# A change to a kernel

A Trainium2 kernel in raw Bass. Each change is traced through the code before it is run; then its result is given, and at the end why.

## The inputs

From the reference program:

~~~python
D_MODEL = 2048
BATCH = 1
SEQ = 256
DEPTH = 1
N_BRANCH = 4
BRANCH_W = D_MODEL // N_BRANCH
NSA_HEADS = 8
NSA_KV_GROUPS = 2
NSA_HEAD_DIM = BRANCH_W // NSA_HEADS
CMP_LEN = 32
CMP_STRIDE = 16
SLC_BLOCK = 64
SLC_TOP_N = 16
WIN = 512
Q_BLOCK = 128
S5_GROUP = 16
S5_GROUPS = BRANCH_W // S5_GROUP
S5_STATE = 64
POOL_WINDOWS = (2, 4, 8, 16)
POOL_GROUPS = len(POOL_WINDOWS)
POOL_GROUP = BRANCH_W // POOL_GROUPS
RET_HEADS = 4
RET_HEAD_DIM = BRANCH_W // RET_HEADS
RET_CHUNK = 128
D_FF = 4 * D_MODEL
PLE_DIM = 256
NORM_EPS = 1e-6
NEG_INF = -1e30
FORCE_BONUS = 1e4
NSA_Q_COLS = NSA_HEADS * NSA_HEAD_DIM
NSA_KV_COLS = 6 * NSA_KV_GROUPS * NSA_HEAD_DIM
NSA_GATE_COLS = 3 * NSA_HEADS
SPLIT_SIZES = (NSA_Q_COLS, NSA_KV_COLS, NSA_GATE_COLS, BRANCH_W, BRANCH_W,
               BRANCH_W, BRANCH_W, BRANCH_W, BRANCH_W, N_BRANCH * D_MODEL)
IN_COLS = sum(SPLIT_SIZES)
kernel_name = "hybrid_nsa_s5_pool_retention_block"
~~~

The reference program's inputs, by name, type and shape:

~~~text
x: float32 [1, 256, 2048]
p: float32 [1, 1, 256, 256]
g_mix: float32 [1, 2048]
w_in: float32 [1, 2048, 12568]
w_cmp_k: float32 [1, 32, 64, 64]
w_cmp_v: float32 [1, 32, 64, 64]
s5_a_re: float32 [1, 32, 64]
s5_a_im: float32 [1, 32, 64]
s5_log_dt: float32 [1, 32]
s5_b_re: float32 [1, 32, 64, 16]
s5_b_im: float32 [1, 32, 64, 16]
s5_c_re: float32 [1, 32, 16, 64]
s5_c_im: float32 [1, 32, 16, 64]
s5_d: float32 [1, 512]
s5_w_glu: float32 [1, 512, 1024]
pool_w: float32 [1, 4, 128, 128]
pool_scale: float32 [1, 512]
w_branch: float32 [1, 4, 512, 2048]
w_out: float32 [1, 2048, 2048]
g_mlp: float32 [1, 2048]
w_mlp_up: float32 [1, 2048, 8192]
w_mlp_down: float32 [1, 8192, 2048]
w_ple_gate: float32 [1, 2048, 2048]
w_ple_proj: float32 [1, 256, 2048]
g_final: float32 [2048]
~~~

## The kernel

This version passes the check below. Parts that the changes do not touch are left out, as marked.

~~~python
import math
from contextlib import ExitStack
import numpy as np
import concourse.bass as bass
from concourse import mybir
F32 = mybir.dt.float32
F32R = mybir.dt.float32r
ALU = mybir.AluOpType
ACT = mybir.ActivationFunctionType
AX_X = mybir.AxisListType.X
P = 128
D = 2048
S = 256
TT = S // P
KT = D // P
CW = 512
TK = 2
NCH = D // CW
TPU = KT // TK
BW = D // 4
NH, NG, DH = 8, 2, 64
R = NH // NG
NCMP = (S - 32) // 16 + 1
CP = 32
RH, RD = 4, 128
SG, SN, SC = 32, 64, 16
ST = SG * SN // P
TH = P
EPS = 1e-6
NEG = -1e30
# ... lines 31 to 39 stand in the diff
RK0 = RQ0 + BW
RV0 = RK0 + BW
RG0 = RV0 + BW
ZS = RG0 + BW
NZ = -(-ZS // CW)
ZLAST = ZS - (NZ - 1) * CW
U_MG = NZ
U_GP = U_MG + 4 * NCH
# ... lines 48 to 60 left out
TP_RET, TP_GLU, TP_M = 0, 1, 2
TP_H = TP_M + NCH
TP_FF = TP_H + NCH
TP_P = TP_FF + NFG * NCH
X_LOADS = [(0, TPU - 1), (1, 1)]
X_SQUARES = [(0, TPU - 1), (1, 2)]
X_SCALED = 4
RING = 4
# ... lines 69 to 75 stand in the diff
A_U5 = A_RS[-1] + 1
A_RQUAD = A_U5 + 2
A_S5 = [A_RQUAD + 2 + 7 * n + (11 if n >= 4 else 0) for n in range(8)]
A_END = 4 * NCH * TPU
def hybrid_layer(nc, a, out):
    ctx = ExitStack()
    with ctx:
        offset = [-(-nc.sbuf_base // 32) * 32]
        names = [0]
        def at(off, shape, dt=F32):
            names[0] += 1
            return nc.alloc_sbuf_tensor_at(f"sb{names[0]}", [P, *shape], dt, offset=off).ap()
        def size(shape):
            return 4 * int(np.prod(shape))
        class Region:
            def __init__(self, off, nbytes):
                self.off, self.end = off, off + nbytes
            def __call__(self, *shape, dt=F32):
                off, self.off = self.off, -(-(self.off + size(shape)) // 32) * 32
                assert self.off <= self.end, (self.off, self.end)
                return at(off, shape, dt)
# ... lines 97 to 100 left out
        KB = 1024
        always = Region(*region(54 * KB))
        ra = region(32 * KB)
        rb = region(32 * KB)
        rc = region(ZS * 2 * 4)
# ... lines 106 to 109 left out
        ident = always(P)
        g_mix = always(KT)
        g_mlp = always(KT)
# ... lines 113 to 120 left out
        u_hi, u_lo = r(KT, S, dt=F32R), r(KT, S, dt=F32R)
        r = Region(*ra)
        v_hi, v_lo = r(KT, S, dt=F32R), r(KT, S, dt=F32R)
        r = Region(*rb)
        o_hi, o_lo = r(KT, S, dt=F32R), r(KT, S, dt=F32R)
        r = Region(*rb)
        f_hi, f_lo = r(KT, S, dt=F32R), r(KT, S, dt=F32R)
        r = Region(*rc)
        z = r(TT, ZS)
        r = Region(*rc)
        m_hi, m_lo = r(KT, S, dt=F32R), r(KT, S, dt=F32R)
        r = Region(*rd)
        xin = r(TT, D)
        xt = r(KT, S)
# ... lines 135 to 142 left out
        w_cmp = m(32, P)
        kv_ct = m(NG, S)
        m = Region(rd[0], 8 * KB)
        rot = m(2, TT, P)
        rtmp = m(BW)
        m = Region(mix_at, mix_end - mix_at)
        band = m(4, 2, S)
        w_pool = m(4, P)
        pool_s = m(4)
# ... lines 152 to 163 stand in the diff
        cmask = m(2, TT, CP)
        tri = m(P)
        prob = m(2, 6 * P)
        prob_t = m(2, 6 * P)
        stat = m(NH, 16)
        cstat = m(4, TT, NH)
        m = Region(mix_at, mix_end - mix_at)
        decay = m(RH, 3 * P)
# ... lines 172 to 180 left out
        rot_c = [at(rb[0] + size((4, S)), [8, TH]), m(8, TH)]
        rot_s = [at(rb[0] + size((KT + 4, S)), [8, TH]), m(8, TH)]
# ... lines 183 to 185 left out
        top = (mix_end - size((2, 4, P))) // 32 * 32
        assert m.off <= top
        s5_b = [s5_b0, at(top, [2, 4, P])]
# ... lines 189 to 194 left out
        junk = at(rd[0], [D])
# ... lines 196 to 200 left out
        h = at(gates_off, [TT, D])
        pgate = at(rb[0], [4, TT * CW])
        g_fin = at(rc[0], [D])
        psum = [ctx.enter_context(nc.psum_tensor(f"ps{i}", [P, 2 * CW], F32)) for i in range(4)]
        acc = psum[:2]
        aux = psum[2:]
# ... lines 207 to 225 left out
        cmp_in = sem("cmp_in")
# ... lines 227 to 240 left out
        out_act = sem("out_act")
        out_sem = sem("out_stored")
        ssq_done = sem("ssq_done")
        var_done = sem("var_done")
        std_done = sem("std_done")
        rstd_done = sem("rstd_done")
        pt_hi = sem("pt_hi")
        pt_lo = sem("pt_lo")
# ... lines 249 to 255 stand in the diff
            "s5_dt s5_arg s5_exp s5_th s5_sin u5_tr u5_sb bu_done bu_used sh_done c_done y5_done y5_gelu y5_hi y5_lo "
            "glu_done sq_done merged_done").split()}
        C = CW
        def cols(w, r0, c0, width=C):
            rows = slice(r0, r0 + TK * P) if isinstance(r0, int) else bass.ds(r0, TK * P)
            cs = slice(c0, c0 + width) if isinstance(c0, int) else bass.ds(c0, width)
            return w[rows, cs].rearrange("(k p) n -> p k n", p=P)
        def load_tile(sp, u, j, src, width=C):
# ... lines 264 to 266 left out
            sp.dma_start(raw[:, s, :].rearrange("p (k n) -> p k n", k=TK)[:, :, 0:width], src)\
                .then_inc(raw_in[s], 16)
        def split_hi(act, u, j):
# ... lines 270 to 274 left out
            act.activation(whi[:, j % RING, :], raw[:, j % RING, :], ACT.Copy).then_inc(hi_done, 1)
# ... lines 276 to 281 left out
        def products(pe, u, j, g, par, x_hi, x_lo, kt, first, last, width=C):
            if first:
# ... lines 284 to 287 left out
            for k in range(TK):
                w_h = whi[:, s, k * C:k * C + width]
                w_l = wlo[:, s, k * C:k * C + width]
                for tt in range(TT):
                    o = acc[par][:, tt * C:tt * C + width]
                    xh = x_hi[:, kt + k, tt * P:(tt + 1) * P]
                    xl = x_lo[:, kt + k, tt * P:(tt + 1) * P]
                    pe.matmul(o, xh, w_h, start=first and k == 0, stop=False)
                    pe.matmul(o, xh, w_l, start=False, stop=False)
                    mm = pe.matmul(o, xl, w_h, start=False, stop=last and k == TK - 1)
            mm.then_inc(tile_used, 1)
        def group_ready(eng, u, j):
            eng.wait_ge(tile_used, u * TPU + (j + 1))
        def quad_in(pe, n, par, src):
            if not isinstance(n, int) or n >= 2:
                pe.wait_ge(tp_lo, n - 1)
            for k in range(4):
                for tt in range(TT):
                    mm = pe.transpose(aux[par][:, k * S + tt * P:k * S + (tt + 1) * P], src(k, tt), ident[:, :])
            mm.then_inc(tp_in, 1)
        def quad_hi(act, n, par, dst, scale=None):
            act.wait_ge(tp_in, n + 1)
            if scale is None:
                act.activation(dst.rearrange("p k t -> p (k t)"), aux[par][:, :], ACT.Copy).then_inc(tp_hi, 1)
                return
            for k in range(4):
                i = act.activation(dst[:, k, :], aux[par][:, k * S:(k + 1) * S], ACT.Copy, scale=scale[:, k:k + 1])
            i.then_inc(tp_hi, 1)
        def quad_lo(v, n, par, dst, hi, scale=None):
            v.wait_ge(tp_hi, n + 1)
            if scale is None:
# ... lines 319 to 321 left out
            for k in range(4):
                i = v.scalar_tensor_tensor(out=dst[:, k, :], in0=aux[par][:, k * S:(k + 1) * S],
                                           scalar=scale[:, k:k + 1], in1=hi[:, k, :].bitcast(F32),
# ... lines 325 to 330 left out
            def until(n):
                while at_tile[0] < min(n, A_END):
                    step(at_tile[0])
                    at_tile[0] += 1
# ... lines 335 to 338 left out
        def _(sp):
            sp.dma_start(g_mix[:, :], a["g_mix"]).then_inc(g_in, 16)
            for i in range(NZ):
# ... lines 342 to 350 left out
                if i == 1:
                    sp.dma_start(s5p[:, :, :], a["s5p"]).then_inc(const_in, 16)
                    sp.dma_start(ident[:, :], a["ident"]).then_inc(const_in, 16)
                    sp.dma_start(g_mlp[:, :], a["g_mlp"]).then_inc(const_in, 16)
                    sp.dma_start(s5_d[:, :], a["s5_d"]).then_inc(const_in, 16)
                    sp.dma_start(p_raw[:, :, :], a["pt"].rearrange("(k p) t -> p k t", p=P)).then_inc(p_in, 16)
                if i == 3:
# ... lines 358 to 363 stand in the diff
                if i == 5:
                    sp.dma_start(w_pool[:, :, :], a["w_pool"].rearrange("g c d -> c g d")).then_inc(pool_in, 16)
            def gate_tile(t):
                i, j = t // TPU, t % TPU
                load_tile(sp, U_MG + i, j, cols(a["w_in"], j * TK * P, ZS + (i % 4) * D + (i // 4) * C))
                if j == LOADED and i:
                    gate_store(i - 1)
# ... lines 371 to 374 left out
            until(A_QTR + LOADED)
            sp.wait_ge(sg["pool_lo"], 1)
            sp.wait_ge(sg["cmp_sum"], 1)
            sp.dma_start(cmask[:, :, :, :], a["cmask"]).then_inc(mask_in, 16)
            sp.dma_start(tri[:, :], a["tri"]).then_inc(mask_in, 16)
# ... lines 380 to 393 left out
            for j in range(TPU):
                if j < 4:
                    src = cols(a["w_glu"], (j % 2) * TK * P, (1 - j // 2) * C)
                else:
                    src = cols(a["w_pp"], 0, (j - 4) * C)
                load_tile(sp, U_GP, j, src)
# ... lines 400 to 439 left out
        def _(pe):
# ... lines 441 to 459 left out
            until(A_BAND)
# ... lines 461 to 463 left out
            for g in range(4):
                pe.matmul(aux[0][:, g * S:(g + 1) * S], z[:, 0, PL0 + g * P:PL0 + (g + 1) * P],
                          band[:, g, 0, :], start=True, stop=False)
                mm = pe.matmul(aux[0][:, g * S + P:(g + 1) * S], z[:, 1, PL0 + g * P:PL0 + (g + 1) * P],
                               band[:, g, 1, P:S], start=False, stop=True)
            mm.then_inc(sg["pool_band"], 1)
            for g in range(NG):
                for tt in range(TT):
                    mm = pe.transpose(aux[1][:, g * S + tt * P:g * S + (tt + 1) * P],
                                      z[:, tt, KV0 + g * P:KV0 + (g + 1) * P], ident[:, :])
            mm.then_inc(sg["cmp_tr"], 1)
            until(A_POOL)
            pe.wait_ge(sg["pool_copied"], 1)
# ... lines 477 to 531 stand in the diff
            for g in range(NG):
                for tt in range(TT):
                    o = (g * TT + tt) * P
                    mm = pe.transpose(aux[1][:, o:o + P], pc[:, tt, g * R:(g + 1) * R, :], ident[:, :])
            mm.then_inc(sg["pc_tr"], 1)
            for hd in range(NH):
                until(A_HEAD[hd] + 3)
                pe.wait_ge(sg["sc_scaled"], hd + 1)
                if hd == 0:
                    pe.wait_ge(sg["pc_sb"], 1)
                if hd >= 1:
                    pe.wait_ge(sg["pt_sb"], 2 * hd)
                blocks = [(i, b) for i in range(2) for b in range(3)]
# ... lines 545 to 572 stand in the diff
            for k in range(4):
                for tt in range(TT):
                    mm = pe.transpose(aux[0][:, k * S + tt * P:k * S + (tt + 1) * P],
                                      z[:, tt, RQ0 + k * P:RQ0 + (k + 1) * P], ident[:, :])
            mm.then_inc(sg["rq_tr"], 1)
            for k in range(4):
                for tt in range(TT):
                    mm = pe.transpose(aux[1][:, k * S + tt * P:k * S + (tt + 1) * P],
                                      z[:, tt, RK0 + k * P:RK0 + (k + 1) * P], ident[:, :])
            mm.then_inc(sg["rk_tr"], 1)
# ... lines 583 to 607 left out
            for k in range(4):
                for tt in range(TT):
                    mm = pe.transpose(aux[0][:, k * S + tt * P:k * S + (tt + 1) * P],
                                      z[:, tt, S50 + k * P:S50 + (k + 1) * P], ident[:, :])
            mm.then_inc(sg["u5_tr"], 1)
# ... lines 613 to 617 left out
            def s5_inputs(n):
# ... lines 619 to 623 left out
                for i in range(4):
                    for im in range(2):
                        o = im * C + i * P
                        mm = pe.matmul(aux[0][:, o:o + P], s5_b[q % 2][:, im, i, :], u5_t[:, q, hf * P:(hf + 1) * P],
                                       start=True, stop=True)
                mm.then_inc(sg["bu_done"], 1)
            def s5_outputs(n):
# ... lines 631 to 637 left out
                for i in range(4):
                    o = aux[1][32 * i:32 * i + 32, (q % 2) * C + hf * P:(q % 2) * C + (hf + 1) * P]
                    pe.matmul(o, s5_c[:, 0, 4 * q + i, :], vr[:, i, :], start=True, stop=False)
                    mm = pe.matmul(o, s5_c[:, 1, 4 * q + i, :], vi[:, i, :], start=False, stop=True)
                mm.then_inc(sg["c_done"], 1)
# ... lines 643 to 683 left out
            def mlp_group(g, first, final):
                for n in range(2 * NCH):
                    up = n < NCH
                    for j in range(TPU):
                        if first and n == 0 and j in (0, TPU - 2):
# ... lines 689 to 693 left out
                        if first and n == 0 and j == 3:
# ... lines 695 to 715 left out
        def _(act):
            act.wait_ge(zeros_done, 1)
            act.activation(rstd[:, 0, 0:1], z[:, 0, 0:1], ACT.Copy)
            act.wait_ge(g_in, 16)
            def x_high(j):
                act.wait_ge(xt_in[j], 16)
                for k in range(TK * j, TK * (j + 1)):
                    i = act.activation(u_hi[:, k, :], xt[:, k, :], ACT.Copy, scale=g_mix[:, k:k + 1])
                i.then_inc(x_hi, 1)
            def leave(i):
                group_ready(act, i, TPU - 1)
                width = C if i < NZ - 1 else ZLAST
                act.activation(z[:, 0, i * C:i * C + width], acc[i % 2][:, 0:width], ACT.Copy,
                               scale=rstd[:, 0, 0:1]).then_inc(grp_free, 1)
# ... lines 730 to 732 left out
            for i in range(NZ):
# ... lines 734 to 748 left out
                if i == 2:
                    act.wait_ge(const_in, 64)
                    act.activation(small[:, 0, :], s5p[:, 2, :], ACT.Exp).then_inc(sg["s5_dt"], 1)
                if i == 3:
                    act.wait_ge(sg["s5_arg"], 1)
                    act.activation(small[:, 2, :], small[:, 1, :], ACT.Exp).then_inc(sg["s5_exp"], 1)
# ... lines 755 to 758 left out
            def gate_tile(t):
                i, j = t // TPU, t % TPU
                split_hi(act, U_MG + i, j + AHEAD)
                if j == TPU - 1:
# ... lines 763 to 765 left out
                    for tt in range(TT):
                        act.activation(gstage[:, i % 2, tt * C:(tt + 1) * C],
                                       acc[(G_MG + i) % 2][:, tt * C:(tt + 1) * C],
                                       ACT.Sigmoid, scale=rstd[:, 0, tt:tt + 1]).then_inc(grp_free, 1)
            until = interleaved(gate_tile)
            until(A_BAND)
            act.wait_ge(sg["pool_band"], 1)
            act.activation(pool_t[:, :, :].rearrange("p g t -> p (g t)"), aux[0][:, :], ACT.Copy)\
                .then_inc(sg["pool_copied"], 1)
            until(A_POOL)
            act.wait_ge(sg["pool_mixed"], 1)
# ... lines 777 to 791 stand in the diff
            for hd in range(NH):
                until(A_HEAD[hd] + 1)
                act.wait_ge(sg["sc_max"], hd + 1)
# ... lines 795 to 811 stand in the diff
                    act.wait_ge(sg["nsa_lo"], hd // 4 + 1)
            until(A_RTR)
            act.wait_ge(sg["rq_tr"], 1)
            act.activation(rq_t[:, :, :].rearrange("p k t -> p (k t)"), aux[0][:, :], ACT.Copy).then_inc(sg["rq_sb"], 1)
            act.wait_ge(sg["rk_tr"], 1)
            act.activation(rk_t[:, :, :].rearrange("p k t -> p (k t)"), aux[1][:, :], ACT.Copy).then_inc(sg["rk_sb"], 1)
            until(A_RTR + 1)
            act.activation(rgate[:, :, :], z[:, :, RG0:RG0 + BW], ACT.Silu).then_inc(sg["rgate_done"], 1)
# ... lines 820 to 834 left out
            act.activation(u5_t[:, :, :].rearrange("p k t -> p (k t)"), aux[0][:, :], ACT.Copy).then_inc(sg["u5_sb"], 1)
            for q in range(4):
# ... lines 837 to 840 left out
                act.activation(y_hi[:, q, :], y5[:, :], ACT.Copy).then_inc(sg["y5_hi"], 1)
            act.wait_ge(p_in, 16)
            act.wait_ge(sg["bu_done"], 4 * TT)
            act.activation(p_hi[:, :, :], p_raw[:, :, :], ACT.Copy).then_inc(pt_hi, 1)
# ... lines 845 to 869 left out
            def mlp_group(g, first, final):
                for n in range(2 * NCH):
                    u = g * (2 * NCH) + (U_FF + n)
                    for j in range(TPU):
# ... lines 874 to 876 left out
                        if first and n == 0 and j == 4:
# ... lines 878 to 883 left out
                        if first and n == 0 and j == TPU - 1:
# ... lines 885 to 889 left out
                    if n < NCH:
                        group_ready(act, u, TPU - 1)
                        for tt in range(TT):
                            act.activation(relu[n % 2][:, tt * C:(tt + 1) * C],
                                           acc[(G_FF + n) % 2][:, tt * C:(tt + 1) * C], ACT.Relu,
                                           scale=rstd[:, 1, tt:tt + 1]).then_inc(grp_free, 1)
# ... lines 896 to 921 left out
            for n in range(NCH):
                hc = h[:, 1, n * C:(n + 1) * C]
                act.activation(hc, hc, ACT.Copy, scale=rstd[:, 2, 1:2]).then_inc(out_act, 1)
# ... lines 925 to 928 left out
        def _(v):
            done = [0]
            def link(ins):
                done[0] += 1
                ins.then_inc(dve, 1)
                v.wait_ge(dve, done[0])
            def mean_square(n):
                v.wait_ge(ssq_done, TT * (n + 1))
                v.tensor_scalar(ssq[:, n, :], ssq[:, n, :], 1.0 / D, EPS, ALU.mult, ALU.add).then_inc(var_done, 1)
# ... lines 938 to 941 left out
            def s5_angles():
# ... lines 943 to 946 left out
                link(v.tensor_scalar(sm(4), sm(3), 1.0 / (2 * math.pi), magic, ALU.mult, ALU.add))
                link(v.tensor_scalar(sm(4), sm(4), -magic, None, ALU.add))
# ... lines 949 to 951 left out
                src = 3
                for part in (p1, p2, p3):
                    link(v.scalar_tensor_tensor(out=sm(5), in0=sm(4), scalar=-part, in1=sm(src), op0=ALU.mult, op1=ALU.add))
                    src = 5
                top = float(np.nextafter(np.float32(math.pi), np.float32(0)))
# ... lines 957 to 959 left out
                v.tensor_scalar(sm(7), sm(7), -1.0, math.pi / 2, ALU.mult, ALU.add).then_inc(sg["s5_th"], 1)
            def s5_numerator():
# ... lines 962 to 964 left out
                link(v.tensor_scalar(sm(10), sm(10), -1.0, None, ALU.add))
# ... lines 966 to 968 left out
                link(v.tensor_tensor(sm(14), sm(12), sm(13), ALU.add))
                link(v.reciprocal(sm(14), sm(14)))
            def s5_coefficients():
                link(v.tensor_tensor(sm(12), sm(10), s5p[:, 0, :], ALU.mult))
                link(v.tensor_tensor(sm(13), sm(11), s5p[:, 1, :], ALU.mult))
                link(v.tensor_tensor(sm(12), sm(12), sm(13), ALU.add))
# ... lines 975 to 981 left out
            def s5_power(k):
                c0, s0, c1, s1 = (20 + 2 * k + i for i in range(4))
                link(v.tensor_tensor(sm(12), sm(c0), sm(c0), ALU.mult))
                link(v.tensor_tensor(sm(13), sm(s0), sm(s0), ALU.mult))
                link(v.tensor_tensor(sm(c1), sm(12), sm(13), ALU.subtract))
                link(v.tensor_tensor(sm(12), sm(c0), sm(s0), ALU.mult))
                link(v.tensor_scalar(sm(s1), sm(12), 2.0, None, ALU.mult))
            def s5_double(half, k, parts=("cos", "sin")):
                c, s_ = rot_c[half], rot_s[half]
                n = 2 ** k
                pw = lambda i: small[:, i, 8 * half:8 * half + 8].rearrange("p (i o) -> p i o", o=1)\
                    .to_broadcast([P, 8, n])
                ck, sk = pw(20 + 2 * k), pw(21 + 2 * k)
                a_, b_ = s5_tmp[:, 0, :, 0:n], s5_tmp[:, 1, :, 0:n]
                if half:
# ... lines 997 to 1004 left out
                if "sin" in parts:
                    link(v.tensor_tensor(a_, c[:, :, 0:n], sk, ALU.mult))
                    link(v.tensor_tensor(b_, s_[:, :, 0:n], ck, ALU.mult))
                    link(v.tensor_tensor(s_[:, :, n:2 * n], a_, b_, ALU.add))
# ... lines 1009 to 1039 left out
                        s5_double(0, j + 2)
                    if i == 7 and 3 <= j < 7:
                        s5_double(0, 5 + (j - 3) // 2, ("sin", "cos")[j % 2])
                if i:
                    leave(i)
                if i == 2:
                    s5_angles()
            def gate_tile(t):
# ... lines 1048 to 1053 stand in the diff
            v.wait_ge(sg["pool_hi"], 4)
            for g in range(4):
                i = v.scalar_tensor_tensor(out=o_lo[:, 8 + g, :], in0=aux[0][:, g * S:(g + 1) * S],
                                           scalar=pool_s[:, g:g + 1], in1=o_hi[:, 8 + g, :].bitcast(F32),
                                           op0=ALU.mult, op1=ALU.subtract)
# ... lines 1059 to 1087 stand in the diff
                                    cstat[:, 0, tt, :].rearrange("p (h o) -> p h o", o=1).to_broadcast([P, NH, CP]),
# ... lines 1089 to 1095 stand in the diff
            link(v.tensor_reduce(cstat[:, 1, :, :], pc[:, :, :, :], AX_X, ALU.add))
            link(v.tensor_scalar(cstat[:, 2, :, :], cstat[:, 1, :, :], 1e-30, None, ALU.max))
            link(v.reciprocal(cstat[:, 3, :, :], cstat[:, 2, :, :]))
            v.wait_ge(sg["ngate_done"], 1)
            link(v.tensor_tensor(cstat[:, 2, :, :], cstat[:, 3, :, :], ngate[:, :, 0:NH], ALU.mult))
            for tt in range(TT):
                i = v.tensor_tensor(pc[:, tt, :, :], pc[:, tt, :, :],
                                    cstat[:, 2, tt, :].rearrange("p (h o) -> p h o", o=1).to_broadcast([P, NH, CP]),
# ... lines 1104 to 1106 left out
            until(A_PCT)
            v.wait_ge(sg["pc_tr"], 1)
            v.tensor_copy(pc_t[:, :, :, :].rearrange("p g t q -> p (g t q)"), aux[1][:, 0:C]).then_inc(sg["pc_sb"], 1)
            def rotate(i):
                c0, tt = (RQ0, RK0)[i // 2], i % 2
                x = z[:, tt, c0:c0 + BW]
                heads = x.rearrange("p (h d) -> p h d", h=RH)
                sw = x.rearrange("p (h i two) -> p h i two", h=RH, two=2)[:, :, :, ::-1]
                cs = rot[:, 0, tt:tt + 1, :].to_broadcast([P, RH, P])
                sn = rot[:, 1, tt:tt + 1, :].to_broadcast([P, RH, P])
                link(v.tensor_tensor(rtmp[:, :].rearrange("p (h i two) -> p h i two", h=RH, two=2), sw,
                                     sn.rearrange("p h (i two) -> p h i two", two=2), ALU.mult))
                link(v.tensor_tensor(heads, heads, cs, ALU.mult))
                v.tensor_tensor(x, x, rtmp[:, :], ALU.add).then_inc(sg["rot_done"], 1)
# ... lines 1121 to 1131 stand in the diff
                v.wait_ge(sg["sc_exp"], 4 * hd + 4)
                link(v.reciprocal(stat[:, hd, 8:12], stat[:, hd, 4:8]))
                for n, tt in enumerate((1, 0)):
                    link(v.tensor_tensor(stat[:, hd, 12 + 2 * n:14 + 2 * n], stat[:, hd, 8 + 2 * n:10 + 2 * n],
                                         ngate[:, tt, NH + hd % 2 * R + hd // 2:3 * NH:NH], ALU.mult))
                for n, (o, w) in enumerate(((0, S), (S, S), (C, P), (C + P, P))):
                    i = v.tensor_scalar(prob[:, hd % 2, o:o + w], prob[:, hd % 2, o:o + w], stat[:, hd, 12 + n:13 + n],
                                        None, ALU.mult)
# ... lines 1140 to 1165 left out
            v.tensor_scalar(rstat[:, 0, :], rstat[:, 0, :], 1.0 / RD, EPS, ALU.mult, ALU.add).then_inc(sg["ry_var"], 1)
# ... lines 1167 to 1179 left out
            def s5_sum(q):
# ... lines 1181 to 1183 left out
                v.scalar_tensor_tensor(out=y5[:, :], in0=u5_t[:, q, :], scalar=s5_d[:, q:q + 1],
                                       in1=aux[1][:, (q % 2) * C:(q % 2) * C + S], op0=ALU.mult, op1=ALU.add)\
# ... lines 1186 to 1191 left out
            by_state = lambda i: sm(i).rearrange("p (i o) -> p i o", o=1).to_broadcast([P, ST, 32])
# ... lines 1193 to 1200 left out
            link(v.tensor_tensor(c_im, wide(sr), wide(si), ALU.add))
            A3 = lambda x: x[:, :, :]
            for n in range(4 * TT):
# ... lines 1204 to 1223 left out
                link(v.tensor_tensor(A3(vr), A3(t1), A3(t2), ALU.add))
# ... lines 1225 to 1232 left out
                for i in range(4):
                    r_ = small[:, 2, 4 * q + i:4 * q + i + 1].to_broadcast([P, TH])
                    for src, dst, st in ((vr, sr, 34), (vi, si, 35)):
                        init = 0.0 if hf == 0 else small[:, st, i:i + 1]
                        link(v.tensor_tensor_scan(dst[:, i, :], r_, src[:, i, :], init, ALU.mult, ALU.add))
# ... lines 1238 to 1251 left out
                if hf == 0:
                    hr, hi_ = vr[:, :, TH - 1], vi[:, :, TH - 1]
                    c1, s1 = small[:, 20, 4 * q:4 * q + 4], small[:, 21, 4 * q:4 * q + 4]
                    a_, b_ = small[:, 36, 0:4], small[:, 37, 0:4]
                    link(v.tensor_tensor(a_, hr, c1, ALU.mult))
                    link(v.tensor_tensor(b_, hi_, s1, ALU.mult))
                    link(v.tensor_tensor(small[:, 34, 0:4], a_, b_, ALU.add))
                    link(v.tensor_tensor(a_, hr, s1, ALU.mult))
# ... lines 1260 to 1292 left out
            for n in range(NCH):
                for j in range(TPU):
                    split_lo(v, U_BR + n, j + AHEAD)
                    if j % 2 == 1:
# ... lines 1297 to 1306 left out
                        else:
# ... lines 1308 to 1310 left out
                            link(v.tensor_tensor(merged[:, :], merged[:, :], prodt[:, :], ALU.add))
# ... lines 1312 to 1314 left out
            def add_residual(n, par):
                hc = h[:, :, n * C:(n + 1) * C]
                v.tensor_tensor(hc, acc[par][:, :].rearrange("p (t n) -> p t n", t=TT), hc, ALU.add)\
# ... lines 1318 to 1329 left out
            def mlp_group(g, first, final):
                for n in range(2 * NCH):
                    u = g * (2 * NCH) + (U_FF + n)
                    for j in range(TPU):
# ... lines 1334 to 1337 left out
                        if first and n == 0 and j == 4:
                            hidden_lo(NCH - 1)
                        if first and n == 0 and j == TPU - 1:
# ... lines 1341 to 1360 left out
            for n in range(NCH):
# ... lines 1362 to 1369 left out
                for tt in range(TT):
# ... lines 1371 to 1374 left out
                    v.tensor_tensor(hc, hc, ga, ALU.add).then_inc(h_done, 1)
            v.wait_ge(last_ssq, TT * NCH)
            link(v.tensor_reduce(ssq[:, 2, :], ssq_last[:, :, :], AX_X, ALU.add))
            v.tensor_scalar(ssq[:, 2, :], ssq[:, 2, :], 1.0 / D, EPS, ALU.mult, ALU.add).then_inc(var_done, 1)
# ... lines 1379 to 1385 left out
def band_matrix():
    t = np.arange(S)
    out = np.zeros((S, 4, S), np.float32)
# ... lines 1389 to 1391 left out
    return np.ascontiguousarray(out.reshape(TT, P, 4, S).transpose(1, 2, 0, 3))
def rotation():
    angle = np.repeat(1.0 / 10000.0 ** np.linspace(0.0, 1.0, RD // 2), 2)
    angle = np.arange(S)[:, None] * angle[None, :]
    sign = np.where(np.arange(RD) % 2 == 0, -1.0, 1.0)
    both = np.stack([np.cos(angle), np.sin(angle) * sign]).reshape(2, TT, P, RD)
    return np.ascontiguousarray(both.transpose(2, 0, 1, 3).astype(np.float32))
def decays():
    gamma = 1.0 - 2.0 ** (-5.0 - np.arange(RH))
    rel = np.arange(S)[None, :] - np.arange(P)[:, None]
    d = np.where(rel >= 0, gamma[:, None, None] ** np.maximum(rel, 0), 0.0) * RD ** -0.5
    d = np.concatenate([d, d[:, :, :P]], axis=2)
    return np.ascontiguousarray(d.transpose(1, 0, 2).astype(np.float32))
def compressed_mask():
    t, n = np.arange(S)[:, None], np.arange(CP)[None, :]
# ... lines 1407 to 1412 stand in the diff
    import concourse.bacc as bacc
    from concourse.bass_utils import run_bass_kernel_spmd
    f32 = np.float32
    x, p = np.asarray(x), np.asarray(p)
    def by_partition(v):
        return np.ascontiguousarray(np.asarray(v).reshape(-1, P).T)
    def states(v):
        return np.asarray(v)[0].reshape(ST, P).T
    w_cmp = np.zeros((P, 32, P), f32)
    w_cmp[:DH, :, :DH] = np.asarray(w_cmp_k)[0].transpose(1, 0, 2)
    w_cmp[DH:, :, DH:] = np.asarray(w_cmp_v)[0].transpose(1, 0, 2)
    s5_b = np.zeros((4, 4, 2, SC, 2, 4, 2, SN), f32)
    s5_c = np.zeros((2, SN, 2, ST, 2, SC), f32)
    for im, (b, c) in enumerate(((s5_b_re, s5_c_re), (s5_b_im, s5_c_im))):
        b = np.asarray(b)[0].reshape(4, 4, 2, SN, SC)
        c = np.asarray(c)[0].reshape(ST, 2, SC, SN)
        for j in range(2):
            for i in range(4):
                s5_b[:, i, j, :, im, i, j, :] = b[:, i, j].transpose(0, 2, 1)
            s5_c[j, :, im, :, j, :] = c[:, j].transpose(2, 0, 1)
# ... lines 1433 to 1440 stand in the diff
    arrays = {
        "x": x[0], "xt": x[0].T, "pt": p[0, 0].T,
        "g_mix": by_partition(g_mix), "g_mlp": by_partition(g_mlp),
        "g_final": np.broadcast_to(np.asarray(g_final)[None, :], (P, D)),
        "w_in": w_in, "w_mix": w_in[:, order], "w_glu": np.asarray(s5_w_glu)[0], "w_pp": np.asarray(w_ple_proj)[0],
        "w_branch": w_branch, "w_out": np.asarray(w_out)[0],
        "w_up": np.asarray(w_mlp_up)[0], "w_down": np.asarray(w_mlp_down)[0], "w_pg": np.asarray(w_ple_gate)[0],
        "w_pool": np.asarray(pool_w)[0], "pool_scale": by_partition(pool_scale), "w_cmp": w_cmp,
# ... lines 1449 to 1455 stand in the diff
    aps = {k[3:]: nc.dram_tensor(k, v.shape, mybir.dt.from_np(v.dtype), kind="ExternalInput").ap()
           for k, v in arrays.items()}
    out = nc.dram_tensor("out", (S, D), F32, kind="ExternalOutput").ap()
    hybrid_layer(nc, aps, out)
    r = run_bass_kernel_spmd(nc, [arrays], core_ids=[0])
    return r.results[0]["out"].reshape(1, S, D)
~~~

## The check

Each version is built for the chip and then run in the instruction-level simulator with its race detector on. The run must end, and the outputs must be finite and agree with the reference within bounds. A version can fail by a data race, a semaphore race, a deadlock, NaN or inf, wrong values, a read of memory that it has not written, or a refusal by the build. The simulator fills memory that was never written with NaN and refuses most reads of bytes that still belong to an earlier tile.

## Change 1, to the kernel above

~~~diff
--- before.py
+++ after.py
@@ -31,9 +31,9 @@
 FF = 4 * D
 NFG = FF // D
 PD = 256
-Q0 = 0
-KV0 = Q0 + NH * DH
-NG0 = KV0 + 6 * NG * DH
+KV0 = 0
+Q0 = KV0 + 6 * NG * DH
+NG0 = Q0 + NH * DH
 S50 = NG0 + 3 * NH
 PL0 = S50 + BW
 RQ0 = PL0 + BW
@@ -69,7 +69,7 @@
 AHEAD = RING - 1
 WARM = 4
 LOADED = 7
-A_BAND, A_POOL, A_QTR, A_KTR, A_CS, A_PCT = 2, 4, 7, 8, 9, 13
+A_BAND, A_POOL, A_SEL, A_QTR, A_KTR, A_CS, A_PCT = 2, 4, 6, 7, 8, 9, 13
 A_HEAD = [14 + 4 * i for i in range(NH)]
 A_RTR = A_HEAD[-1] + 5
 A_RS = [A_RTR + 2 + i for i in range(RH)]
@@ -152,12 +152,13 @@
         pool_t = m(4, S)
         s5_tmp = m(2, 8, TH // 2)
         m = Region(mix_at, mix_end - mix_at)
-        q_t = m(4, S)
-        k_t = m(2, S)
-        kvc = m(NG, R, CP)
-        xg = m(NG, P)
-        xk = m(P)
-        kc_t = m(CP)
+        q_t = m(NH + 1, S)
+        k_t = m(NG, S)
+        o_tail = size((12, S))
+        cmp_sel = at(rb[0] + o_tail, [2 * NG, P])
+        cmp_part = at(rb[0] + o_tail + size((2 * NG, P)), [2, 3 * DH])
+        xg = at(rb[0] + size((KT, S)) + o_tail, [NH, DH])
+        kc_t = at(rb[0] + size((KT, S)) + o_tail + size((NH, DH)), [NG, CP])
         pc = m(TT, NH, CP)
         pc_t = m(NG, TT, P)
         ngate = m(TT, 3 * NH)
@@ -249,7 +250,7 @@
         dve = sem("dve_step")
         sg = {n: sem(n) for n in (
             "pool_band pool_copied pool_mixed pool_hi pool_lo "
-            "cmp_tr cmp_copied cmp_sum cmp_sb xg_tr xg_sb kc_tr kc_sb q_tr q_sb k_tr k_sb "
+            "cmp_tr cmp_copied cmp_sum cmp_sb xg_zero xg_sum xg_sb q_tr q_sb k_tr k_sb "
             "ngate_done cs_done cs_sub cs_exp pc_done pc_tr pc_sb "
             "sc_done sc_max sc_exp sc_scaled pt_tr pt_sb pv_done nsa_hi nsa_lo "
             "rot_done rq_tr rq_sb rk_tr rk_sb rs_done rs_dec ry_done ry_ssq ry_var ry_std rgate_done ret_done "
@@ -358,6 +359,7 @@
                     sp.wait_ge(x_lo, TPU)
                     sp.wait_ge(ssq_done, TT)
                     sp.dma_start(w_cmp[:, :, :], a["w_cmp"]).then_inc(cmp_in, 16)
+                    sp.dma_start(cmp_sel[:, :, :], a["cmp_sel"]).then_inc(cmp_in, 16)
                     sp.dma_start(pool_s[:, :], a["pool_scale"]).then_inc(pool_in, 16)
                 if i == 4:
                     sp.dma_start(band[:, :, :, :], a["band"]).then_inc(pool_in, 16)
@@ -477,55 +479,74 @@
             for g in range(4):
                 mm = pe.matmul(aux[0][:, g * S:(g + 1) * S], w_pool[:, g, :], pool_t[:, g, :], start=True, stop=True)
             mm.then_inc(sg["pool_mixed"], 1)
-            pe.wait_ge(cmp_in, 16)
+            pe.wait_ge(cmp_in, 32)
             pe.wait_ge(sg["cmp_copied"], 1)
-            o = aux[1][:, C:C + NG * NCMP].rearrange("p (g n) -> p g n", g=NG)
-            for l in range(32):
-                mm = pe.matmul(o, w_cmp[:, l, :], kv_ct[:, :, l:l + 16 * (NCMP - 1) + 1:16],
-                               start=l == 0, stop=l == 31)
+            for b0 in range(0, 16, 4):
+                for i in range(4):
+                    mm = pe.matmul(aux[1][32 * i:32 * i + 32, C:C + 2 * P], kv_ct[:, :, b0 + i:S:16],
+                                   w_cmp[:, b0 + i:32:16, :], start=b0 == 0, stop=b0 == 12)
             mm.then_inc(sg["cmp_sum"], 1)
+            until(A_SEL)
+            pe.wait_ge(sg["cmp_sb"], 1)
+            for g in range(NG):
+                for i in range(2):
+                    pe.matmul(aux[1][:, g * DH:(g + 1) * DH], cmp_sel[:, 2 * g + i, :], cmp_part[:, i, P:P + DH],
+                              start=i == 0, stop=i == 1)
+            for g in range(NG):
+                for i in range(2):
+                    mm = pe.matmul(aux[1][:, P + g * CP:P + (g + 1) * CP], cmp_part[:, i, 0:P],
+                                   cmp_sel[:, 2 * g + i, 0:CP], start=i == 0, stop=i == 1)
+            mm.then_inc(sg["xg_sum"], 1)
+            def q_pairs(c0, o):
+                for tt in range(TT):
+                    mm = pe.transpose(o[:, tt * P:(tt + 1) * P], z[:, tt, c0:c0 + P], ident[:, :])
+                return mm
+            def q_block(hd, half):
+                return hd // 2 if half == hd % 2 else NH // 2 + (hd + 1) // 2
             until(A_QTR)
             pe.wait_ge(sg["pool_lo"], 1)
             for k in range(4):
-                for tt in range(TT):
-                    mm = pe.transpose(aux[0][:, k * S + tt * P:k * S + (tt + 1) * P],
-                                      z[:, tt, Q0 + k * P:Q0 + (k + 1) * P], ident[:, :])
+                mm = q_pairs(Q0 + k * P, aux[0][:, k * S:(k + 1) * S])
             mm.then_inc(sg["q_tr"], 1)
-            pe.wait_ge(sg["cmp_sb"], 1)
-            for g in range(NG):
-                mm = pe.transpose(aux[1][:, g * P:(g + 1) * P], kvc[:, g, :, :], ident[:, :])
-            mm.then_inc(sg["xg_tr"], 1)
             until(A_KTR)
-            pe.wait_ge(sg["xg_sb"], 1)
-            pe.transpose(aux[1][:, C:C + CP], xk[0:CP, :], ident[0:CP, 0:CP]).then_inc(sg["kc_tr"], 1)
-            pe.wait_ge(sg["q_sb"], 1)
-            for i in range(2):
-                c0 = KV0 + (2 + 2 * i) * P
-                for tt in range(TT):
-                    o = i * S + tt * P
-                    mm = pe.transpose(aux[0][:, o:o + P], z[:, tt, c0:c0 + P], ident[:, :])
-            mm.then_inc(sg["k_tr"], 1)
-            until(A_CS)
-            pe.wait_ge(sg["kc_sb"], 1)
             for g in range(NG):
                 for tt in range(TT):
-                    for rr in range(R):
-                        o = g * C + (tt * R + rr) * CP
-                        mm = pe.matmul(aux[1][:, o:o + CP], q_t[g * DH:(g + 1) * DH, rr, tt * P:(tt + 1) * P],
-                                       kc_t[g * DH:(g + 1) * DH, :], start=True, stop=True)
-            mm.then_inc(sg["cs_done"], 1)
-            pe.wait_ge(sg["k_sb"], 1)
+                    o = C + g * S + tt * P
+                    mm = pe.transpose(aux[1][:, o:o + P], z[:, tt, KV0 + (2 + g) * P:KV0 + (3 + g) * P], ident[:, :])
+            mm.then_inc(sg["k_tr"], 1)
+            pe.wait_ge(sg["xg_sb"], 1)
+            q_pairs(Q0 + 4 * P - DH, aux[1][:, S:2 * S])
+            pe.wait_ge(sg["q_sb"], 1)
+            for k in range(4):
+                mm = q_pairs(Q0 + k * P - DH, aux[0][:, k * S:(k + 1) * S])
+            mm.then_inc(sg["q_tr"], 1)
+            def cmp_scores(rr):
+                for g in range(NG):
+                    for tt in range(TT):
+                        o = tt * C + (g * R + rr) * CP
+                        mm = pe.matmul(aux[1][:, o:o + CP],
+                                       q_t[tt * DH:(tt + 1) * DH, q_block(2 * rr + g, tt), tt * P:(tt + 1) * P],
+                                       kc_t[tt * DH:(tt + 1) * DH, g, :], start=True, stop=True)
+                return mm
             def scores(hd):
-                lo = DH * (hd % 2)
                 if hd >= 1:
                     pe.wait_ge(sg["sc_exp"], 4 * hd)
                 for tt in (1, 0):
+                    n = (tt + 1) * P
                     for i in range(2):
-                        n = (tt + 1) * P
-                        o = (0 if tt else C) + i * n
-                        mm = pe.matmul(aux[0][:, o:o + n], q_t[lo:lo + DH, hd // 2, tt * P:(tt + 1) * P],
-                                       k_t[lo:lo + DH, i, 0:n], start=True, stop=True)
+                        o = i * C + (0 if tt else S)
+                        mm = pe.matmul(aux[0][:, o:o + n],
+                                       q_t[i * DH:(i + 1) * DH, q_block(hd, i), tt * P:(tt + 1) * P],
+                                       k_t[i * DH:(i + 1) * DH, hd % 2, 0:n], start=True, stop=True)
                 mm.then_inc(sg["sc_done"], 1)
+            until(A_CS)
+            pe.wait_ge(sg["k_sb"], 1)
+            pe.wait_ge(sg["q_sb"], 2)
+            cmp_scores(0)
+            cmp_scores(1)
+            until(A_CS + 1)
+            cmp_scores(2)
+            cmp_scores(3).then_inc(sg["cs_done"], 1)
             scores(0)
             until(A_PCT)
             pe.wait_ge(sg["pc_done"], 1)
@@ -545,28 +566,29 @@
                 for n, (i, b) in enumerate(blocks):
                     src = prob[:, hd % 2, :]
                     s0 = 4 * P + i * P if b == 0 else i * 2 * P + (b - 1) * P
-                    o = aux[1][:, n * P:(n + 1) * P] if n < 4 else aux[0][:, C + 2 * P + (n - 4) * P:C + 2 * P + (n - 3) * P]
+                    o = aux[1][:, n * P:(n + 1) * P] if n < 4 else aux[0][:, (n - 4) * C + 3 * P:(n - 3) * C]
                     mm = pe.transpose(o, src[:, s0:s0 + P], ident[:, :])
                 mm.then_inc(sg["pt_tr"], 1)
                 until(A_HEAD[hd] + 4)
                 pe.wait_ge(sg["pt_sb"], 2 * hd + 2)
                 if hd + 1 < NH:
                     scores(hd + 1)
-                lo = DH * (hd % 2)
-                g = hd % 2
-                if hd == 4:
+                if hd % 2 == 0:
+                    continue
+                rr = hd // 2
+                if rr == 2:
                     pe.wait_ge(sg["nsa_lo"], 1)
-                o = aux[1][lo:lo + DH, C + (hd // 2 % 2) * S:C + (hd // 2 % 2 + 1) * S]
-                first = True
+                o = [aux[1][g * DH:(g + 1) * DH, C + rr % 2 * S:C + (rr % 2 + 1) * S] for g in range(NG)]
                 for i in range(2):
-                    v0 = KV0 + (3 + 2 * i) * P + g * DH
                     for kt in range(2):
-                        b = prob_t[:, hd % 2, (3 * i + 2 * kt) * P:(3 * i + 2 + kt) * P]
-                        pe.matmul(o[:, kt * P:S], z[:, kt, v0:v0 + DH], b, start=first, stop=False)
-                        first = False
-                rr = hd // 2
-                pe.matmul(o, xg[rr * CP:(rr + 1) * CP, g, DH:P], pc_t[rr * CP:(rr + 1) * CP, g, :, :],
-                          start=False, stop=True).then_inc(sg["pv_done"], 1)
+                        for g in range(NG):
+                            v0 = KV0 + (4 + i) * P + g * DH
+                            pe.matmul(o[g][:, kt * P:S], z[:, kt, v0:v0 + DH],
+                                      prob_t[:, g, (3 * i + 2 * kt) * P:(3 * i + 2 + kt) * P],
+                                      start=i == 0 and kt == 0, stop=False)
+                for g in range(NG):
+                    mm = pe.matmul(o[g], xg[:, 2 * rr + g, :], pc_t[:, g, :, :], start=False, stop=True)
+                mm.then_inc(sg["pv_done"], 1)
             until(A_RTR)
             pe.wait_ge(sg["nsa_lo"], 2)
             pe.wait_ge(sg["rot_done"], 4)
@@ -777,15 +799,20 @@
             for g in range(4):
                 act.activation(o_hi[:, 8 + g, :], aux[0][:, g * S:(g + 1) * S], ACT.Copy, scale=pool_s[:, g:g + 1])\
                     .then_inc(sg["pool_hi"], 1)
+            def q_heads(half):
+                act.wait_ge(sg["q_tr"], half + 1)
+                if half:
+                    act.activation(q_t[:, NH, :], aux[1][:, S:2 * S], ACT.Copy, scale=DH ** -0.5)
+                act.activation(q_t[:, 4 * half:4 * half + 4, :].rearrange("p k t -> p (k t)"), aux[0][:, :], ACT.Copy,
+                               scale=DH ** -0.5).then_inc(sg["q_sb"], 1)
             until(A_QTR)
-            act.wait_ge(sg["q_tr"], 1)
-            act.activation(q_t[:, :, :].rearrange("p k t -> p (k t)"), aux[0][:, :], ACT.Copy, scale=DH ** -0.5)\
-                .then_inc(sg["q_sb"], 1)
+            q_heads(0)
             until(A_KTR)
             act.wait_ge(sg["k_tr"], 1)
-            act.activation(k_t[:, :, :].rearrange("p k t -> p (k t)"), aux[0][:, 0:2 * S], ACT.Copy).then_inc(sg["k_sb"], 1)
+            act.activation(k_t[:, :, :].rearrange("p k t -> p (k t)"), aux[1][:, C:2 * C], ACT.Copy).then_inc(sg["k_sb"], 1)
+            q_heads(1)
             act.activation(ngate[:, :, :], z[:, :, NG0:NG0 + 3 * NH], ACT.Sigmoid).then_inc(sg["ngate_done"], 1)
-            until(A_CS + 2)
+            until(A_CS + 3)
             act.wait_ge(sg["cs_sub"], 1)
             act.activation(pc[:, :, :, :].rearrange("p t h n -> p (t h n)"),
                            pc[:, :, :, :].rearrange("p t h n -> p (t h n)"), ACT.Exp).then_inc(sg["cs_exp"], 1)
@@ -795,17 +822,20 @@
                 if hd >= 2:
                     act.wait_ge(sg["pt_tr"], hd - 1)
                 for n, (o, w) in enumerate(((0, S), (S, S), (C, P), (C + P, P))):
-                    act.activation(prob[:, hd % 2, o:o + w], aux[0][:, o:o + w], ACT.Exp, bias=stat[:, hd, n:n + 1],
+                    src = n % 2 * C + n // 2 * S
+                    act.activation(prob[:, hd % 2, o:o + w], aux[0][:, src:src + w], ACT.Exp, bias=stat[:, hd, n:n + 1],
                                    accum_out=stat[:, hd, 4 + n:5 + n]).then_inc(sg["sc_exp"], 1)
                 until(A_HEAD[hd] + 3)
                 act.wait_ge(sg["pt_tr"], hd + 1)
                 if hd >= 2:
-                    act.wait_ge(sg["pv_done"], hd - 1)
+                    act.wait_ge(sg["pv_done"], hd // 2)
                 act.activation(prob_t[:, hd % 2, 0:C], aux[1][:, 0:C], ACT.Copy).then_inc(sg["pt_sb"], 1)
-                act.activation(prob_t[:, hd % 2, C:6 * P], aux[0][:, C + S:2 * C], ACT.Copy).then_inc(sg["pt_sb"], 1)
+                act.activation(prob_t[:, hd % 2, C:6 * P].rearrange("p (i k) -> p i k", i=2),
+                               aux[0][:, :].rearrange("p (i k) -> p i k", i=2)[:, :, 3 * P:4 * P], ACT.Copy)\
+                    .then_inc(sg["pt_sb"], 1)
                 if hd % 4 == 3:
                     until(A_HEAD[hd] + 4)
-                    act.wait_ge(sg["pv_done"], hd + 1)
+                    act.wait_ge(sg["pv_done"], hd // 2 + 1)
                     k = hd // 4 * 2
                     act.activation(o_hi[:, k:k + 2, :].rearrange("p k t -> p (k t)"), aux[1][:, C:2 * C], ACT.Copy)\
                         .then_inc(sg["nsa_hi"], 1)
@@ -1048,6 +1078,7 @@
                 split_lo(v, U_MG + t // TPU, t % TPU + AHEAD)
             until = interleaved(gate_tile)
             until(A_BAND)
+            v.memset(xg[:, :, :], 0.0).then_inc(sg["xg_zero"], 1)
             v.wait_ge(sg["cmp_tr"], 1)
             v.tensor_copy(kv_ct[:, :, :].rearrange("p g t -> p (g t)"), aux[1][:, 0:NG * S]).then_inc(sg["cmp_copied"], 1)
             until(A_POOL)
@@ -1059,29 +1090,27 @@
             i.then_inc(sg["pool_lo"], 1)
             v.wait_ge(sg["cmp_sum"], 1)
             v.wait_ge(sg["pool_lo"], 1)
-            link(v.memset(kvc[:, :, :, :], 0.0))
-            for g in range(NG):
-                src = aux[1][:, C + g * NCMP:C + (g + 1) * NCMP].rearrange("p (o n) -> p o n", o=1)
-                i = v.tensor_copy(kvc[:, g, :, 0:NCMP], src.to_broadcast([P, R, NCMP]))
-            i.then_inc(sg["cmp_sb"], 1)
-            until(A_QTR)
-            v.wait_ge(sg["xg_tr"], 1)
-            v.tensor_copy(xg[:, :, :].rearrange("p g e -> p (g e)"), aux[1][:, 0:NG * P])
-            v.tensor_copy(xk[0:CP, :].rearrange("p (g e) -> p g e", g=NG),
-                          aux[1][0:CP, 0:NG * P].rearrange("p (g e) -> p g e", g=NG)[:, :, 0:DH]).then_inc(sg["xg_sb"], 1)
-            until(A_KTR)
-            v.wait_ge(sg["kc_tr"], 1)
-            v.tensor_copy(kc_t[:, :], aux[1][:, C:C + CP]).then_inc(sg["kc_sb"], 1)
-            until(A_CS)
+            for i in range(2):
+                k = aux[1][:, C + i * P:C + i * P + DH].rearrange("p (o e) -> p o e", o=1)
+                v.tensor_copy(cmp_part[:, i, 0:P].rearrange("p (o e) -> p o e", o=2), k.to_broadcast([P, 2, DH]))
+            v.tensor_copy(cmp_part[:, :, P:P + DH],
+                          aux[1][:, C:C + 2 * P].rearrange("p (a e) -> p a e", a=2)[:, :, DH:P]).then_inc(sg["cmp_sb"], 1)
+            until(A_SEL)
+            v.wait_ge(sg["xg_sum"], 1)
+            v.wait_ge(sg["xg_zero"], 1)
+            for rr in range(R):
+                rows = slice(rr * CP, (rr + 1) * CP)
+                v.tensor_copy(xg[rows, 2 * rr:2 * rr + 2, :].rearrange("p g e -> p (g e)"), aux[1][rows, 0:NG * DH])
+            v.tensor_copy(kc_t[:, :, :].rearrange("p g n -> p (g n)"), aux[1][:, P:P + NG * CP]).then_inc(sg["xg_sb"], 1)
+            until(A_CS + 1)
             v.wait_ge(sg["cs_done"], 1)
             v.wait_ge(mask_in, 32)
-            sc = aux[1][:, :].rearrange("p (g x) -> p g x", g=NG)[:, :, 0:TT * R * CP]\
-                .rearrange("p g (t r n) -> p t g r n", t=TT, r=R)
+            sc = aux[1][:, :].rearrange("p (t x) -> p t x", t=TT)[:, :, 0:NH * CP]\
+                .rearrange("p t (h n) -> p t h n", h=NH)
             def bc_mask(which, tt):
                 return cmask[:, which, tt:tt + 1, :].to_broadcast([P, NH, CP])
             for tt in range(TT):
-                link(v.tensor_tensor(pc[:, tt, :, :].rearrange("p (g r) n -> p g r n", g=NG), sc[:, tt, :, :, :],
-                                     bc_mask(0, tt).rearrange("p (g r) n -> p g r n", g=NG), ALU.add))
+                link(v.tensor_tensor(pc[:, tt, :, :], sc[:, tt, :, :], bc_mask(0, tt), ALU.add))
             link(v.tensor_reduce(cstat[:, 0, :, :], pc[:, :, :, :], AX_X, ALU.max))
             for tt in range(TT):
                 i = v.tensor_tensor(pc[:, tt, :, :], pc[:, tt, :, :],
@@ -1089,7 +1118,7 @@
                                     ALU.subtract)
                 link(i)
             v.sem_inc(sg["cs_sub"], 1)
-            until(A_CS + 2)
+            until(A_CS + 3)
             v.wait_ge(sg["cs_exp"], 1)
             for tt in range(TT):
                 link(v.tensor_tensor(pc[:, tt, :, :], pc[:, tt, :, :], bc_mask(1, tt), ALU.mult))
@@ -1121,11 +1150,12 @@
             for hd in range(NH):
                 until(A_HEAD[hd])
                 v.wait_ge(sg["sc_done"], hd + 1)
-                s1 = aux[0][:, 0:C].rearrange("p (i k) -> p i k", i=2)
-                s0 = aux[0][:, C:C + S].rearrange("p (i k) -> p i k", i=2)
-                tri2 = tri[:, :].rearrange("p (o k) -> p o k", o=1).to_broadcast([P, 2, P])
-                link(v.tensor_tensor(s1[:, :, P:S], s1[:, :, P:S], tri2, ALU.add))
-                link(v.tensor_tensor(s0, s0, tri2, ALU.add))
+                both = aux[0][:, :].rearrange("p (i k) -> p i k", i=2)
+                s1, s0 = both[:, :, 0:S], both[:, :, S:S + P]
+                for i in range(2):
+                    edge = both[:, i, P:3 * P].rearrange("p (b k) -> p b k", b=2)
+                    link(v.tensor_tensor(edge, edge, tri[:, :].rearrange("p (o k) -> p o k", o=1).to_broadcast([P, 2, P]),
+                                         ALU.add))
                 v.tensor_reduce(stat[:, hd, 0:2], s1, AX_X, ALU.max, negate=True)
                 v.tensor_reduce(stat[:, hd, 2:4], s0, AX_X, ALU.max, negate=True).then_inc(sg["sc_max"], 1)
                 until(A_HEAD[hd] + 1)
@@ -1407,6 +1437,13 @@
     seen = (n < NCMP) & (16 * n + 31 <= t)
     both = np.stack([np.where(seen, 0.0, NEG), seen.astype(np.float64)]).reshape(2, TT, P, CP)
     return np.ascontiguousarray(both.transpose(2, 0, 1, 3).astype(np.float32))
+def block_sums():
+    sel = np.zeros((4, NG, 16, NG, 2, R, CP), np.float32)
+    for g in range(NG):
+        for half in range(2):
+            for n in range(NCMP):
+                sel[:, g, n + half, g, half, :, n] = 1.0
+    return np.ascontiguousarray(sel.reshape(P, 2 * NG, P))
 def kernel(x, p, g_mix, w_in, w_cmp_k, w_cmp_v, s5_a_re, s5_a_im, s5_log_dt, s5_b_re, s5_b_im,
            s5_c_re, s5_c_im, s5_d, s5_w_glu, pool_w, pool_scale, w_branch, w_out, g_mlp,
            w_mlp_up, w_mlp_down, w_ple_gate, w_ple_proj, g_final):
@@ -1433,8 +1470,9 @@
     dt = np.broadcast_to(np.asarray(s5_log_dt)[0][:, None], (SG, SN)).reshape(ST, P).T
     causal = np.arange(P)[None, :] <= np.arange(P)[:, None]
     head_order = np.arange(NH * DH).reshape(NG, R, DH).transpose(1, 0, 2).ravel()
-    pair_order = np.arange(2 * NG * DH).reshape(2, NG, DH).transpose(1, 0, 2).ravel()
-    order = np.concatenate([Q0 + head_order, KV0 + pair_order, np.arange(KV0 + 2 * P, ZS)])
+    kinds = NH * DH + np.arange(6 * NG * DH).reshape(6, NG, DH)
+    order = np.concatenate([kinds[[0, 1]].transpose(1, 0, 2).ravel(), kinds[[2, 4]].transpose(1, 0, 2).ravel(),
+                            kinds[3].ravel(), kinds[5].ravel(), head_order, np.arange(NG0, ZS)])
     w_in = np.asarray(w_in)[0]
     w_branch = np.asarray(w_branch)[0].reshape(D, D)
     w_branch = np.concatenate([w_branch[head_order], w_branch[BW:]])
@@ -1449,7 +1487,7 @@
         "s5p": np.stack([states(s5_a_re), states(s5_a_im), dt], axis=1),
         "s5_b": s5_b.reshape(4, P, 2, 4, P), "s5_c": s5_c.reshape(P, 2, ST, 32), "s5_d": by_partition(s5_d),
         "ident": np.eye(P, dtype=f32), "band": band_matrix(), "rot": rotation(), "decay": decays(),
-        "cmask": compressed_mask(), "tri": np.where(causal, 0.0, NEG).astype(f32),
+        "cmask": compressed_mask(), "cmp_sel": block_sums(), "tri": np.where(causal, 0.0, NEG).astype(f32),
     }
     arrays = {f"in_{k}": np.ascontiguousarray(v) for k, v in arrays.items()}
     nc = bacc.Bacc("TRN2", target_bir_lowering=False, num_devices=1)
~~~

### Trace

1. Hunks in order.
- Columns: KV0=0, Q0=768, NG0=1280. New stage A_SEL=6.
- Buffers: q_t has 9 blocks and k_t is per group. cmp_sel, cmp_part, xg and kc_t move into rb. kvc and xk go.
- Semaphores: xg_tr, kc_tr and kc_sb go; xg_zero and xg_sum come.
- SP: cmp_sel load on cmp_in.
- PE: compression as quadrant partial sums, selector matmuls, q/k transposes, cmp_scores, a scores bank per `i`, paired PV.
- ACT: two q copies, exp sources, prob_t tail.
- DVE: xg memset, cmp_part, xg and kc_t copies, mask view, tri edges.
- Host: block_sums, `order`.

2. Is the column order right? `order` is kinds 0,1 by group (0..255), kinds 2,4 by group (256..511), kind 3 (512..639), kind 5 (640..767), then heads (768..1279), then arange(1280, ZS). The k transposes read `KV0 + (2 + g) * P`, putting slc k on partitions 0..63 and win k on 64..127. V reads `KV0 + (4 + i) * P + g * DH`. All of these match.

3. Do q blocks hit the right head? hd=0, half 1 gives block 4, columns 704..831, rows 64..127 = 768..831: head 0. hd=3, half 0 gives block 6, starting at 768+256-64=960=768+3*64. hd=7, half 0 gives block 8 from 1216. Block 8 is copied from `aux[1][:, S:2 * S]`. Its upper rows and block 4's lower rows hold other z columns and are never selected.

4. Compression. For b=b0+i the stationary operand is 2*16=32 columns, the moving one w_cmp[b], w_cmp[b+16], 256 columns. Output goes to quadrant i of aux[1]'s second bank. `start=b0 == 0` occurs once per quadrant, and the Trainium skill (PSUM) limits first_mm's clear to the bank × written quadrants, so i=1 does not erase i=0. Column tiles may share a bank.
block_sums sets row (quadrant, g, n+half) for column n; n+half is at most 15. Summing four quadrants gives all 32 taps. V lands replicated over R, K duplicated on both halves. Columns 15..31 are zero, finite. The math holds.

5. Bytes. rb is 32768: o_hi 16384 then o_lo. o_tail=12288. cmp_sel 2048 + cmp_part 1536 = 3584 of 4096; xg 2048 + kc_t 256 = 2304 of 4096. Pool writes blocks 8..11 and rot_c[0]/rot_s[0] take 4..7, so neither overlaps. The mix region goes from 8832 to 11264 for the changed buffers, ending at 29632 after cstat. mix_end is in left-out lines, so no total can be formed.

6. Does the larger q_t clobber live data? In the mix overlay band is 0..8191, w_pool 8192..10239, pool_s 10240, pool_t 10272..14367, s5_tmp to 18463. q_t[8] (8192..9215) and k_t (9216..11263) are written after the second q_tr or k_tr, which PE issues after `pe.wait_ge(sg["pool_lo"], 1)`; pool_lo follows the last pool_s use. cmask now starts at 15552, over s5_tmp. SP waits for pool_lo, later on the DVE queue than s5_double. Ordered.

7. First reads of the new buffers. cmp_sel: `pe.wait_ge(cmp_in, 32)` equals two DMAs of 16, so no partial count passes. cmp_part: all 192 columns of both halves are written, then cmp_sb. xg: memset, `v.wait_ge(sg["xg_zero"], 1)`, four row-block copies, then kc_t carries xg_sb; the DVE queue is FIFO. Rows outside rr stay zero, so the full-K product in `xg[:, 2 * rr + g, :]` adds only head rr. Retention later reuses these bytes, after nsa_lo 2, hence after pv_done 4.

8. aux[1] banks. The selector writes the first bank after kv_ct was copied out (cmp_copied). k_tr writes the second bank after cmp_sb. q_pairs to the first bank follows xg_sb. Meanwhile ACT may read k from the second bank: different banks. cmp_scores waits k_sb and q_sb 2, and block 8's copy precedes the q_sb 2 copy on ACT. aux[0] is rewritten only after q_sb 1.

9. Could two row tiles meet in one bank, which the skill says must be kept apart? cmp_scores: tt=0 rows 0..63 to `tt * C`=0, tt=1 rows 64..127 to C. scores: i=0 to bank 0, i=1 to bank 1. Each row tile owns one bank. PV is K=128 throughout, differing in column tile only.

10. Score layout. Sources for n=0..3 are 0, 512, 256, 768, matching tt=1 at 0 and tt=0 at S. Edge P:3P covers the tt=1 diagonal and the tt=0 block. Maxima go to stat 0:2 and 2:4. Transposes n=4,5 use 384..511 and 896..1023, outside the scores; the rearranged ACT copy picks exactly those. cmp logits have h=g*R+rr, as the mask, ngate and pc_tr use.

11. Waits for paired heads. PV at hd=1,3,5,7 gives pv_done 1..4. ACT overwriting prob_t[0] at hd=2 waits 1; hd=4 waits 2; hd=6 waits 3; each comes from the previous odd head. nsa_hi waits 2 at hd=3 and 4 at hd=7. `if rr == 2` waits nsa_lo 1, issued after hd=3. PE issues scores(hd+1) before `continue`, so no score is skipped.

12. Is there a cycle with the ring of 4? Before A_SEL DVE has split through tile 6, so PE runs tiles 0..5 and waits cmp_sb, which DVE issues before its own until(6). DVE's tile 8 needs tile 4 used: done. ACT until(8) needs PE tile 7, reached after q_tr and before xg_sb. DVE until(10) splits tile 12, needing tile 8: PE runs it before k_sb. PE tile 9 needs split 9, made at t=6. ACT until(12) needs tile 10, run by PE heading for A_PCT=13 without needing cs_sub; DVE's split through 12 suffices. No cycle.

13. Operand rules. GpSimd touches no PSUM, each DVE add has one PSUM input, writes are fp32, and partition starts are 0/32/64/96. Each matmul output stays in one bank.

14. Weighing: no fault was found. What remains open is the hidden mix_end and any hidden early user of the rb tail. The riskiest new access is block 8's round trip through aux[1] S:2S beside xg; `pe.wait_ge(sg["xg_sb"], 1)` closes its write and `pe.wait_ge(sg["q_sb"], 2)` its reuse. The forecast is a pass.

Verdict before the run: it passes the check (chance of passing: 85 in 100).

### Result

The version passed the check. It also gave the right result on a Trainium2 chip.

## Why change 1 passed

A near version failed with a data race:

~~~text
PsumBankConflict: PSUM bank conflict (core 0): PE WRITE(ps3) and the earlier DVE READ(ps3) both use PSUM bank 6, partitions 0-31, and nothing orders them: the earlier instruction is DVE instruction #224 and engine PE is only synchronized with DVE instructions through #218.
Prior Instruction I-11490 : DVE TensorCopy out=[dt.float32@sb47_95_set:[[64, 128], [1, 64]]] in=[dt.float32@ps3_set+128:[[1024, 128], [1, 64]]]  update:S[xg_sb]++1
[cut]
~~~

From that version to this one:

~~~diff
--- before.py
+++ after.py
@@ -515,4 +515,5 @@
                     mm = pe.transpose(aux[1][:, o:o + P], z[:, tt, KV0 + (2 + g) * P:KV0 + (3 + g) * P], ident[:, :])
             mm.then_inc(sg["k_tr"], 1)
+            pe.wait_ge(sg["xg_sb"], 1)
             q_pairs(Q0 + 4 * P - DH, aux[1][:, S:2 * S])
             pe.wait_ge(sg["q_sb"], 1)
@@ -540,5 +541,4 @@
                 mm.then_inc(sg["sc_done"], 1)
             until(A_CS)
-            pe.wait_ge(sg["xg_sb"], 1)
             pe.wait_ge(sg["k_sb"], 1)
             pe.wait_ge(sg["q_sb"], 2)
~~~

Bank 6 is the tight spot. DVE fills `kc_t` from `aux[1][:, P:P + NG * CP]`, columns 128 to 191. PE then puts the ninth q block in `aux[1][:, S:2 * S]`, columns 256 to 511. The bytes are disjoint, but the 2 KiB bank holds 512 fp32 columns, so both touch one bank.

The PSUM page gives the rule: guard by bank × quadrant, not by address. In the passing version `pe.wait_ge(sg["xg_sb"], 1)` stands before `q_pairs(Q0 + 4 * P - DH, aux[1][:, S:2 * S])`. The increment sits on the `kc_t` copy, the last DVE read there; the `xg` copies precede it on DVE's FIFO queue.

The near version had the same wait after `until(A_CS)`. That still protected the use of `kc_t` by `cmp_scores`, but not the bank. Its message names DVE instruction #224, a read of `ps3_set+128` with 64 columns that updates `xg_sb`: the `kc_t` copy. PE was synchronized only through #218. The printed part of the message shows no PE operand. By the code the writer is a transpose of `q_pairs` into columns 256 to 511, likely the first: in the near version it is the only PE write to bank 6 between the selector matmuls, which the `kc_t` copy waits for, and the later wait on `xg_sb`. The k transposes before it write the other bank, from column C on.

The trace in hindsight. The forecast was right. Step 8 decided it: "q_pairs to the first bank follows xg_sb". Step 14 named that same write as the riskiest access, with the wait that closes it, and the near run failed on that bank once the wait stood later. Recount: 11264 and 29632 bytes for the mix buffers, 3584 and 2304 of 4096 in the rb tails, and pv_done 1 to 4 all hold. The result settles the doubt over the hidden `mix_end`, since the build accepted the layout, and over an early user of the rb tail. Step 5 had left `mix_end` open; steps 7 and 11 lean on the left-out `nsa_lo` increments, and step 12 on left-out ring waits.

To carry over. When a change places a new PE output in a PSUM bank that VectorE is still draining, check that a wait on the last read of the whole bank stands before that write, even if the columns are disjoint and the copied data is needed only later.
